# A change to a kernel

A Trainium2 kernel in raw Bass. Each change is traced through the code before it is run; then its result is given, and at the end why.

## The inputs

From the reference program:

~~~python
D_MODEL = 1024
BATCH = 1
SEQ = 1024
DEPTH = 1
CHUNK = 64
D_MIX = D_MODEL
SWA_HEADS = 8
SWA_KV_HEADS = 2
SWA_HEAD_DIM = 64
SWA_GROUP = SWA_HEADS // SWA_KV_HEADS
SWA_WIDTH = SWA_HEADS * SWA_HEAD_DIM
SWA_KV_WIDTH = SWA_KV_HEADS * SWA_HEAD_DIM
WINDOW = 128
WINDOW_CHUNKS = WINDOW // CHUNK
GLA_HEADS = 4
GLA_KEY_DIM = 64
GLA_VAL_DIM = 128
GLA_K_WIDTH = GLA_HEADS * GLA_KEY_DIM
GLA_V_WIDTH = GLA_HEADS * GLA_VAL_DIM
GLA_GATE_RANK = 16
GLA_TAU = 16.0
N_EXPERTS = 32
TOP_K = 4
D_FF_EXPERT = D_MODEL
SWIGLU_LIMIT = 7.0
SWIGLU_ALPHA = 1.702
EXPERT_BLOCK = 128
EPS = 1e-6
IN_SPLITS = (SWA_WIDTH, SWA_KV_WIDTH, SWA_KV_WIDTH, GLA_K_WIDTH, GLA_K_WIDTH, GLA_V_WIDTH, GLA_GATE_RANK, GLA_V_WIDTH)
D_IN_PROJ = sum(IN_SPLITS)
kernel_name = "hymba_gla_swa_sink_moe_adaln_block"
_drawn_inputs = setup_inputs
def setup_inputs(seed: int = 0) -> dict:
    key = jax.random.key(seed)
    ks = jax.random.split(key, 24)
    L, D, E, F = DEPTH, D_MODEL, N_EXPERTS, D_FF_EXPERT
    def nrm(k, shape, scale):
        return jax.random.normal(k, shape, jnp.float32) * scale
    return {
        "x": nrm(ks[0], (BATCH, SEQ, D), 1.0),
        "c": nrm(ks[1], (BATCH, D), 1.0),
        "norm1_g": 1.0 + nrm(ks[2], (L, D), 0.05),
        "w_ada": nrm(ks[3], (L, D, 6 * D), 0.5 * D ** -0.5),
        "b_ada": nrm(ks[4], (L, 6 * D), 0.02),
        "w_in": nrm(ks[5], (L, D, D_IN_PROJ), D ** -0.5),
        "q_norm_g": 1.0 + nrm(ks[6], (L, SWA_HEAD_DIM), 0.05),
        "k_norm_g": 1.0 + nrm(ks[7], (L, SWA_HEAD_DIM), 0.05),
        "sinks": nrm(ks[8], (L, SWA_HEADS), 0.5),
        "w_gla_gate2": nrm(ks[9], (L, GLA_GATE_RANK, GLA_K_WIDTH), GLA_GATE_RANK ** -0.5),
        "b_gla_gate": nrm(ks[10], (L, GLA_K_WIDTH), 0.1),
        "gla_norm_g": 1.0 + nrm(ks[11], (L, GLA_VAL_DIM), 0.05),
        "w_out": nrm(ks[12], (L, D_MIX, D), D_MIX ** -0.5),
        "norm2_g": 1.0 + nrm(ks[13], (L, D), 0.05),
        "w_router": nrm(ks[14], (L, D, E), D ** -0.5),
        "b_router": nrm(ks[15], (L, E), 0.01),
        "w_gate": nrm(ks[16], (L, E, D, F), D ** -0.5),
        "b_gate": nrm(ks[17], (L, E, F), 0.02),
        "w_up": nrm(ks[18], (L, E, D, F), D ** -0.5),
        "b_up": nrm(ks[19], (L, E, F), 0.02),
        "w_down": nrm(ks[20], (L, E, F, D), F ** -0.5),
        "b_down": nrm(ks[21], (L, E, D), 0.02),
    }
def setup_inputs(seed=0):
    import zlib
    import numpy as np
    out = dict(_drawn_inputs(seed))
    spreads = {}
    factors = {'norm1_g': 2.822,
     'q_norm_g': 7.469,
     'k_norm_g': 8.0,
     'sinks': 8.0,
     'b_gla_gate': 4.481,
     'gla_norm_g': 3.776,
     'b_router': 24.985,
     'b_gate': 34.066,
     'b_up': 47.561,
     'b_down': 34.093,
     'norm2_g': 3.872}
    for name, (base, spread) in spreads.items():
        noise = np.random.default_rng([zlib.crc32(name.encode()), seed]).standard_normal(out[name].shape)
        drawn = base * np.exp(spread * noise) if base else spread * noise
        out[name] = __import__('jax').numpy.asarray(drawn.astype(out[name].dtype))
    for name, factor in factors.items():
        out[name] = (out[name] * factor).astype(out[name].dtype)
    return out
~~~

## The kernel

This version passes the check below. Parts that the changes do not touch are left out, as marked.

~~~python
import math
from contextlib import ExitStack
import numpy as np
import concourse.bass as bass
from concourse import mybir
F32 = mybir.dt.float32
F32R = mybir.dt.float32r
I32 = mybir.dt.int32
U32 = mybir.dt.uint32
ALU = mybir.AluOpType
ACT = mybir.ActivationFunctionType
AX_X = mybir.AxisListType.X
P = 128
D = 1024
T = 1024
KT = D // P
NT = T // P
CH = 64
# ... lines 19 to 32 left out
NE, TOPK = 32, 4
LIMIT, ALPHA = 7.0, 1.702
NEG = -1.0e30
CAP = 192
CAP2 = CAP - P
MAXJ = (T - 1) // CAP
MAXOV = (T * TOPK) // CAP
MAIN = NE * CAP
SLOTS = (NE + MAXOV) * CAP
TABLE = SLOTS + CAP
# ... lines 43 to 45 left out
NRAW, NHL = 6, 4
LEAD = 3
assert 8 + LEAD == NCH - 1
POOL_CHUNKS = (1, 4, 7, 10)
ACOLS = 512
NA = 6 * D // ACOLS
EARLY = 5
# ... lines 53 to 60 stand in the diff
def constants():
    u = np.arange(P)[:, None]
    t = np.arange(P)[None, :]
    same = lambda b: (u // b) == (t // b)
    mid = BASE * (t // BASE) + BASE // 2 - 1
    base_q = ((u > mid) & (u <= t)).astype(np.float32) - ((u > t) & (u <= mid)).astype(np.float32)
    e = [base_q, (same(CH) & (u <= t)).astype(np.float32)]
# ... lines 68 to 70 left out
    e += [-base_q, (same(CH) & (u > t)).astype(np.float32)]
# ... lines 72 to 75 left out
    a = np.arange(CH)[:, None]
    j = np.arange(2 * CH)[None, :]
    dist = np.abs(CH + a - j).astype(np.float32)
    alibi = (-slopes[:, None, None] * dist).reshape(QH // 2, P, P).transpose(1, 0, 2)
    parts = {
        "ident": np.eye(P, dtype=np.float32),
        "ones": np.ones((P, P), np.float32),
        "before": (u < t).astype(np.float32),
# ... lines 84 to 87 left out
        "slot0": np.tile(np.arange(NE, dtype=np.float32) * CAP, (P, 1)),
        "over": np.tile(np.repeat(np.arange(MAXOV, dtype=np.float32), NE), (P, 1)),
        "token": (np.arange(NT)[None, :] * P + np.arange(P)[:, None]).astype(np.float32),
# ... lines 91 to 104 left out
class Steps:
    def __init__(self, eng, sem, tile, count):
        self.eng, self.sem, self.base, self.count, self.n = eng, sem, tile * count, count, 0
    def __call__(self, instruction, then_wait=True):
        instruction.then_inc(self.sem, 1)
        self.n += 1
        if then_wait:
            self.eng.wait_ge(self.sem, self.base + self.n)
    def end(self):
        assert self.n == self.count, (self.n, self.count)
def build(nc, a, out):
    ctx = ExitStack()
    with ctx:
        def sem(name):
            return ctx.enter_context(nc.semaphore(name))
        def sb(stack, name, shape, dt=F32):
            return stack.enter_context(nc.sbuf_tensor(name, shape, dt))
# ... lines 122 to 124 left out
        slot_dram = nc.dram_tensor("slot_dram", [TABLE, 1], I32, kind="Internal").ap()
        rows_dram = nc.dram_tensor("rows_dram", [SLOTS, D], F32, kind="Internal").ap()
        tr0, tr1, pj0, pj1, pj2, sa, s_b, gb = [
            ctx.enter_context(nc.psum_tensor(n, [P, 512], F32))
            for n in ("tr0", "tr1", "pj0", "pj1", "pj2", "sa", "s_b", "gb")]
        const = sb(ctx, "const", [P, CONST.shape[1]])
        late = sb(ctx, "late", [P, 8, ACOLS])
        onehot = sb(ctx, "onehot", [P, NT, TOPK, NE])
        weights = sb(ctx, "weights", [P, NT, TOPK])
        slot_all = sb(ctx, "slot_all", [P, NT * TOPK], I32)
        slot_main = sb(ctx, "slot_main", [P, NT * TOPK], I32)
        slot_over = sb(ctx, "slot_over", [P, NT * TOPK], I32)
        w_main = sb(ctx, "w_main", [P, NT * TOPK])
        w_over = sb(ctx, "w_over", [P, NT * TOPK])
        blocks = sb(ctx, "blocks", [1, 3], I32)
        token_i = sb(ctx, "token_i", [P, NT], I32)
        expert_of = sb(ctx, "expert_of", [1, NE + MAXOV], I32)
        wide_of = sb(ctx, "wide_of", [1, NE + MAXOV], I32)
        def cst(name, rows=P):
            at, n = CONST_AT[name]
            return const[0:rows, at:at + n]
        ident = cst("ident")
        mix = ExitStack()
        sh1 = sb(mix, "sh1", [P, D])
        gs1 = sb(mix, "gs1", [P, D])
        g1, sh2, gs2, g2 = [late[:, 2 * i:2 * i + 2, :].rearrange("p a n -> p (a n)") for i in range(4)]
        c_act = sb(mix, "c_act", [P, KT])
# ... lines 152 to 170 left out
        qT = sb(early, "qT", [HD, 2, QH, CH])
        kTw = sb(early, "kTw", [HD, KVH, CH + P])
# ... lines 173 to 207 left out
        w_o = sb(mix, "w_o", [P, KT, D])
        y_in = [sb(mix, f"y_in{i}", [P, KT, P]) for i in range(2)]
        x_res = [sb(mix, f"x_res{i}", [P, D]) for i in range(2)]
        h2 = [sb(mix, f"h2_{i}", [P, D]) for i in range(2)]
        h2T = sb(mix, "h2T", [P, KT, P])
        w_r = sb(mix, "w_r", [P, KT, NE])
        n2_wide = sb(mix, "n2_wide", [P, D])
        br_wide = sb(mix, "br_wide", [P, NE])
        ss2 = sb(mix, "ss2", [P, 2])
        lg = sb(mix, "lg", [P, NE])
        top = sb(mix, "top", [P, 8])
        topi = sb(mix, "topi", [P, 8], U32)
        topf = sb(mix, "topf", [P, 4])
        tope = sb(mix, "tope", [P, 4])
        tops = sb(mix, "tops", [P, 2])
        zero_i = sb(mix, "zero_i", [P, TABLE // P], I32)
        chosen = sb(mix, "chosen", [P, NT, NE])
        prior = sb(mix, "prior", [P, NT + 1, NE])
        slotmap = sb(mix, "slotmap", [P, NT, NE])
        far = sb(mix, "far", [P, NT, NE])
        count = sb(mix, "count", [P, NE])
        more = sb(mix, "more", [P, MAXJ, NE])
        incl = sb(mix, "incl", [P, NE])
# ... lines 231 to 236 stand in the diff
        part_d = ExitStack()
        b_cols = sb(part_d, "b_cols", [P, 3, KT, NE])
        b_now = sb(part_d, "b_now", [P, 3, KT])
        slot_ids = sb(part_d, "slot_ids", [P, 2], I32)
        x_got = sb(part_d, "x_got", [P, 2, D])
        xT = sb(part_d, "xT", [P, KT, 2, CAP], F32R)
        g_sb = sb(part_d, "g_sb", [P, 2, CAP])
        u_sb = sb(part_d, "u_sb", [P, 2, CAP])
        sg_sb = sb(part_d, "sg_sb", [P, 2, CAP])
        av_sb = sb(part_d, "av_sb", [P, 2, CAP])
        actT = sb(part_d, "actT", [P, KT, 2, CAP], F32R)
        yT2 = sb(part_d, "yT2", [P, 4, 2, CAP])
# ... lines 249 to 254 left out
        raw = [sb(part_d, f"raw{i}", [P, KT, WCOLS]) for i in range(NRAW)]
        part_d.close()
        part_e = ExitStack()
        rows = [sb(part_e, f"rows{i}", [P, D]) for i in range(NROWS)]
# ... lines 259 to 292 left out
        wo_filled, x1_steps, x1_ready = sem("wo_filled"), sem("x1_steps"), sem("x1_ready")
        ss2_ready, r2_steps, r2_ready = sem("ss2_ready"), sem("r2_steps"), sem("r2_ready")
        h2_steps, h2_ready = sem("h2_steps"), sem("h2_ready")
        c_stored = [sem(f"c_stored{i}") for i in range(2)]
        h2t_filled, h2t_lo, h2t_hi, lg_filled = sem("h2t_filled"), sem("h2t_lo"), sem("h2t_hi"), sem("lg_filled")
# ... lines 298 to 304 stand in the diff
        hi_ready, lo_dve, lo_pool = sem("hi_ready"), sem("lo_dve"), sem("lo_pool")
        ids_loaded, x_gathered = sem("ids_loaded"), sem("x_gathered")
        xt_filled, xt_hi, xt_lo = sem("xt_filled"), sem("xt_hi"), sem("xt_lo")
        b_now_ready = sem("b_now_ready")
# ... lines 309 to 313 left out
        row_loaded = [sem(f"row_loaded{i}") for i in range(NROWS)]
# ... lines 315 to 318 left out
        block = ctx.enter_context(nc.Block())
        def apart(eng):
            eng.sem_inc(passed, 1)
        @block.sync
        def _(sp):
# ... lines 324 to 327 left out
            for i in range(EARLY):
# ... lines 329 to 333 left out
                if i == 1:
                    sp.dma_start(n1_wide[:], a["norm1_g"].broadcast_to([P, D])).then_inc(norms_loaded, 16)
# ... lines 336 to 340 left out
            sp.dma_start(bg_wide[:], a["b_gla_gate"].broadcast_to([P, GKW])).then_inc(small_loaded, 16)
            sp.dma_start(gn_wide[:], a["gla_norm_g"].broadcast_to([P, GV])).then_inc(small_loaded, 16)
            for half in range(2):
# ... lines 344 to 348 left out
                for chunk in range(2):
                    sp.dma_start(sink[lo:hi, 4 * chunk:4 * chunk + 4],
                                 a["sinks"].rearrange("a (j two) -> a two j", two=2)[:, half, :].broadcast_to([CH, 4]),
                                 allow_slow_non_contiguous=True).then_inc(small_loaded, 16)
            def load_x(n):
                sp.wait_ge(h_steps, n * 6 - 2)
                sp.dma_start(x_in[:], a["x"][0, bass.ds(n * P, P), :]).then_inc(x_loaded, 16)
            def store_y(m):
# ... lines 357 to 359 left out
                sp.dma_start(y_dram[bass.ds(m, 1)].rearrange("a p n -> (a p) n"),
                             yT[:].rearrange("p k t -> p (k t)")).then_inc(y_stored, 16)
            def load_late(j):
                wait(sp, mod_filled, EARLY + j if not isinstance(j, int) or j else 0)
                sp.dma_start(ada_late[:], w_ada[:, :, bass.ds(j * ACOLS + EARLY * ACOLS, ACOLS)]).then_inc(ada_loaded[0], 16)
                sp.dma_start(b_row_late[:], a["b_ada"][:, bass.ds(j * ACOLS + EARLY * ACOLS, ACOLS)]).then_inc(ada_loaded[0], 16)
# ... lines 366 to 368 left out
            with sp.Fori(0, NT - 3) as m:
# ... lines 370 to 378 left out
            sp.dma_start(br_wide[:], a["b_router"].broadcast_to([P, NE])).then_inc(rt_loaded, 16)
            sp.dma_start(n2_wide[:], a["norm2_g"].broadcast_to([P, D])).then_inc(rt_loaded, 16)
            def load_c(t, s):
                sp.dma_start(y_in[s][:].rearrange("p k t -> p (k t)"),
                             y_dram[bass.ds(t, 1)].rearrange("a p n -> (a p) n")).then_inc(yx_loaded[s], 16)
                sp.dma_start(x_res[s][:], a["x"][0, bass.ds(t * P, P), :]).then_inc(yx_loaded[s], 16)
# ... lines 385 to 390 left out
            last_b = [(la_ready, NT), (y_ready, NT), (s0_ready, NT)]
            def load_w(e, b, ci):
                which, c = chunk_of(ci)
                s = ci % NRAW
                g = b * NCH + ci - NRAW + 1
                if not (isinstance(g, int) and g <= 0):
                    wait_split(sp, b, ci - NRAW, g)
                src = w_of[which]
                src = src[bass.ds(e, 1)].rearrange("a (k p) n -> p (a k) n", p=P)
                sp.dma_start(raw[s][:], src[:, :, c * WCOLS:(c + 1) * WCOLS]).then_inc(raw_loaded[s], 16)
            def wait_split(eng, b, ci, g):
                eng.wait_ge(hi_ready, g)
                apart(eng)
                bb, cc = (b, ci) if ci >= 0 else (b - 1, ci + NCH)
                on_pool = sum(1 for x in range(cc + 1) if x in POOL_CHUNKS)
                pool_count = bb * len(POOL_CHUNKS) + on_pool
                dve_count = bb * (NCH - len(POOL_CHUNKS)) + (cc + 1 - on_pool)
                if cc in POOL_CHUNKS:
# ... lines 409 to 419 stand in the diff
                sp.wait_ge(h2_ready, t + 1)
                sp.dma_start(h2_dram[bass.ds(t * P, P), :], h2[s][:]).then_inc(c_stored[s], 16)
            with sp.Fori(0, NT // 2 - 1) as i:
                for s in range(2):
# ... lines 424 to 429 stand in the diff
            for s in range(2):
                sp.wait_ge(c_stored[s], 16 * NT)
            for j, name in enumerate(("b_gate", "b_up", "b_down")):
                sp.dma_start(b_rows[:, j, :], a[name][0]).then_inc(bias_loaded, 16)
            for ci in range(NRAW, NCH):
                load_w(0, 0, ci)
            with sp.Fori(1, NE) as b:
                for ci in range(NCH):
                    load_w(b, b, ci)
            sp.wait_ge(slots_ready, 2)
            further = sp.value_load(blocks[0:1, 1:2], min_val=0, max_val=MAXOV)
            with sp.If(further > 0):
                total = sp.value_load(blocks[0:1, 0:1], min_val=NE + 1, max_val=NE + MAXOV)
                with sp.Fori(NE, total) as b:
                    e = sp.value_load(expert_of[0:1, bass.ds(b, 1)], min_val=0, max_val=NE - 1)
                    for ci in range(NCH):
                        load_w(e, b, ci)
            with sp.Else():
                sp.nop()
# ... lines 449 to 460 left out
            def after_experts():
                n_blocks = sp.value_load(blocks[0:1, 0:1], min_val=NE, max_val=NE + MAXOV)
# ... lines 463 to 465 left out
                apart(sp)
            after_experts()
            with sp.If(further > 0):
# ... lines 469 to 474 left out
            with sp.Else():
# ... lines 476 to 478 left out
            sp.nop()
        @block.gpsimd
        def _(pool):
            for s in range(3):
                pool.wait_ge(mod_taken[s], EARLY_TAKEN[s])
            def norm_in(n):
                st = Steps(pool, h_steps, n, 6)
                st.n = 1
                pool.wait_ge(h_steps, n * 6 + 1)
                apart(pool)
                st(nc.gpsimd.tensor_scalar(ssx[:, 0:1], ssx[:, 0:1], 1.0 / D, EPS, ALU.mult, ALU.add))
                st(nc.gpsimd.tensor_tensor(ssx[:, 1:2], ssx[:, 0:1], cst("minus_half"), ALU.pow))
                apart(pool)
                st(nc.gpsimd.tensor_scalar(h[:], x_in[:], ssx[:, 1:2], None, ALU.mult))
                st(nc.gpsimd.tensor_tensor(h[:], h[:], gs1[:], ALU.mult))
                st(nc.gpsimd.tensor_tensor(h[:], h[:], sh1[:], ALU.add))
                st.end()
            def rq_pow(n):
                st = Steps(pool, rq_steps, n, 1)
                pool.wait_ge(ss_ready, n * 2 + 2)
                apart(pool)
                st(nc.gpsimd.tensor_scalar(rq[:], ssq[:], 1.0 / HD, EPS, ALU.mult, ALU.add))
                nc.gpsimd.tensor_tensor(rq[:], rq[:], cst("minus_half").broadcast_to([P, QH + KVH]), ALU.pow).then_inc(rq_ready, 1)
                st.end()
            def ro_pow(m):
                st = Steps(pool, ro_steps, m, 1)
                pool.wait_ge(so_ready, m + 1)
                apart(pool)
                st(nc.gpsimd.tensor_scalar(ro[:], sso[:], 1.0 / GV, EPS, ALU.mult, ALU.add))
                nc.gpsimd.tensor_tensor(ro[:], ro[:], cst("minus_half").broadcast_to([P, GH]), ALU.pow).then_inc(ro_ready, 1)
# ... lines 509 to 512 left out
            with pool.Fori(0, NT - 2) as m:
# ... lines 514 to 519 left out
            def r2_pow(t):
                st = Steps(pool, r2_steps, t, 1)
                pool.wait_ge(ss2_ready, t + 1)
                apart(pool)
                st(nc.gpsimd.tensor_scalar(ss2[:, 0:1], ss2[:, 0:1], 1.0 / D, EPS, ALU.mult, ALU.add))
                nc.gpsimd.tensor_tensor(ss2[:, 1:2], ss2[:, 0:1], cst("minus_half"), ALU.pow).then_inc(r2_ready, 1)
                st.end()
# ... lines 527 to 541 stand in the diff
                wait(pool, x_gathered, b * 32)
                pool.dma_start(slot_ids[:, 0:1], slot_dram[bass.ds(b * CAP, P), :]).then_inc(ids_loaded, 16)
                pool.dma_start(slot_ids[0:CAP2, 1:2], slot_dram[bass.ds(b * CAP + P, CAP2), :]).then_inc(ids_loaded, 16)
            def gather(b):
                pool.wait_ge(ids_loaded, b * 32 + 32)
                wait(pool, xt_filled, b * 4)
                apart(pool)
                nc.gpsimd.indirect_dma_start(x_got[:, 0, :], None, h2_dram,
                                             bass.IndirectOffsetOnAxis(slot_ids[:, 0:1], 0)).then_inc(x_gathered, 16)
                nc.gpsimd.indirect_dma_start(x_got[0:CAP2, 1, :], None, h2_dram,
                                             bass.IndirectOffsetOnAxis(slot_ids[0:CAP2, 1:2], 0)).then_inc(x_gathered, 16)
            load_ids(0)
# ... lines 554 to 559 stand in the diff
                    pool.wait_ge(hi_ready, b * NCH + ci + 1)
                    nc.gpsimd.tensor_tensor(w_lo[ci % NHL][:], raw[ci % NRAW][:], w_hi[ci % NHL][:].bitcast(F32),
                                            ALU.subtract).then_inc(lo_pool, 1)
                    if i == 0:
                        gather(b + 1)
            further = pool.value_load(blocks[0:1, 1:2], min_val=0, max_val=MAXOV)
# ... lines 566 to 568 left out
            apart(pool)
            def fetch(table, source, first):
                for j in range(NT * TOPK):
                    n = first + j
                    if n >= NROWS:
                        pool.wait_ge(row_used, n - NROWS + 1)
                    nc.gpsimd.indirect_dma_start(rows[n % NROWS][:], None, source,
                                                 bass.IndirectOffsetOnAxis(table[:, j:j + 1], 0)
                                                 ).then_inc(row_loaded[n % NROWS], 16)
            with pool.If(further > 0):
                fetch(slot_over, rows_dram, 0)
                fetch(slot_main, rows_dram[0:MAIN, :], NT * TOPK)
            with pool.Else():
                fetch(slot_main, rows_dram[0:MAIN, :], 0)
            pool.nop()
        @block.scalar
        def _(act):
# ... lines 586 to 610 left out
            def take_q(n):
                act.wait_ge(qk_filled, n + 1)
                wait(act, sc_filled, n)
                nc.scalar.activation(qT[:, :, 0:QH:2, :].rearrange("p c h t -> p h c t"),
                                     tr0[0:HD, :].rearrange("p (h c t) -> p h c t", t=CH, c=2),
                                     ACT.Copy, scale=qk_g[0:HD, 0:1])
                act.wait_ge(k_moved, n + 1)
                nc.scalar.activation(kTw[:, 0, CH:], sa[0:HD, 0:P], ACT.Copy,
# ... lines 619 to 630 left out
            def softplus(n):
                st = Steps(act, zl_steps, n, 1)
# ... lines 633 to 648 left out
            def take_pv(m):
                act.wait_ge(pv_filled, m + 1)
                wait(act, y_stored, m * 16)
                v = sa[0:HD, :].rearrange("p (h q) -> p h q", q=CH)
                nc.scalar.copy(yT[0:HD, 0:4, 0:CH], v[:, 0:QH:2, :])
                nc.scalar.copy(yT[HD:P, 0:4, 0:CH], v[:, 1:QH:2, :]).then_inc(pv_a, 1)
# ... lines 655 to 660 left out
            def take_kg(m):
                act.wait_ge(kg_filled, m + 1)
                for chunk in range(2):
                    rows_of = slice(chunk * CH, (chunk + 1) * CH)
# ... lines 665 to 676 left out
            def take_late(m):
                act.wait_ge(mod_filled, m + EARLY)
                apart(act)
                nc.scalar.copy(late[:, bass.ds(m, 1), :].rearrange("p a n -> p (a n)"), gb[:]).then_inc(mod_taken[0], 1)
# ... lines 681 to 741 left out
            act.wait_ge(slots_ready, 2)
# ... lines 743 to 746 left out
            def high_part(b, ci):
                act.wait_ge(raw_loaded[ci % NRAW], (b * (NCH // NRAW) + ci // NRAW + 1) * 16)
# ... lines 749 to 752 left out
                nc.scalar.copy(w_hi[ci % NHL][:], raw[ci % NRAW][:]).then_inc(hi_ready, 1)
            def x_high(b, q):
                act.wait_ge(xt_filled, b * 4 + q + 1)
                bank = (tr0, tr1)[q % 2]
                nc.scalar.copy(xT[:, 2 * q:2 * q + 2, 0, :],
                               bank[:, 0:2 * CAP].rearrange("p (k t) -> p k t", t=CAP)).then_inc(xt_hi, 1)
# ... lines 759 to 818 left out
            def store_rows(b):
                act.wait_ge(y_taken, b * 2 + 2)
                act.dma_start(rows_dram[bass.ds(b * CAP, P), :], y_out[:, 0, :]).then_inc(rows_stored, 16)
                act.dma_start(rows_dram[bass.ds(b * CAP + P, CAP2), :], y_out[0:CAP2, 1, :]).then_inc(rows_stored, 16)
            further = act.value_load(blocks[0:1, 1:2], min_val=0, max_val=MAXOV)
            with act.If(further > 0):
                for s in range(2):
                    act.wait_ge(c_stored[s], 16 * NT)
                for at_row in range(MAIN, SLOTS, T):
                    n = min(T, SLOTS - at_row)
                    act.dma_start(rows_dram[at_row:at_row + n, :], h2_dram[0:n, :]).then_inc(tail_filled, 16)
                act.wait_ge(tail_filled, 16 * math.ceil((SLOTS - MAIN) / T))
# ... lines 831 to 833 left out
            act.wait_ge(table_cleared, 16)
# ... lines 835 to 852 left out
        def _(dve):
# ... lines 854 to 860 left out
                ins = nc.vector.tensor_scalar(c_wide[:, k, :], cst("ones"), c_act[:, k:k + 1], None, ALU.mult)
# ... lines 862 to 873 left out
            for i in (2, 3):
                half = slice((i - 2) * ACOLS, (i - 1) * ACOLS)
                dve.wait_ge(mod_filled, i + 1)
                nc.vector.scalar_tensor_tensor(gs1[:, half], (pj0, pj1, pj2)[i % 3][:], 1.0, n1_wide[:, half],
                                               ALU.add, ALU.mult).then_inc(mod_taken[i % 3], 1)
# ... lines 879 to 894 left out
            def heads_squared(n):
                dve.wait_ge(sq_squared, n + 1)
                wait(dve, rq_ready, n)
                nc.vector.tensor_reduce(ssq[:, 0:QH], sqs[:, 0:QW].rearrange("p (h d) -> p h d", d=HD),
                                        AX_X, ALU.add).then_inc(ss_ready, 1)
            def keys_squared(n):
                dve.wait_ge(skv_squared, n + 1)
                nc.vector.tensor_reduce(ssq[:, QH:], sqs[:, QW:].rearrange("p (h d) -> p h d", d=HD),
                                        AX_X, ALU.add).then_inc(ss_ready, 1)
# ... lines 904 to 921 left out
            def take_qk(n):
                wait(dve, sc_filled, n)
                nc.vector.tensor_copy(kTw[:, :, 0:CH], kTw[:, :, P:P + CH]).then_inc(k_moved, 1)
# ... lines 925 to 956 left out
            def softmax_max(m):
# ... lines 958 to 965 left out
                nc.vector.tensor_tensor(stat[:, 2, :], sink[:], stat[:, 1, :], ALU.add).then_inc(max_ready, 1)
# ... lines 967 to 976 left out
            def take_pT(m):
                dve.wait_ge(pt_filled, m + 1)
                wait(dve, pv_filled, m)
                nc.vector.tensor_copy(pT[:, 1, :], s_b[:]).then_inc(pt_b, 1)
            def take_pv(m):
                dve.wait_ge(pv_filled, m + 1)
                wait(dve, y_stored, m * 16)
                v = s_b[0:HD, :].rearrange("p (h q) -> p h q", q=CH)
                nc.vector.tensor_copy(yT[0:HD, 0:4, CH:P], v[:, 0:QH:2, :])
                nc.vector.tensor_copy(yT[HD:P, 0:4, CH:P], v[:, 1:QH:2, :]).then_inc(pv_b, 1)
            def decayed(m, c):
# ... lines 988 to 991 left out
                nc.vector.tensor_tensor(qf[:, c], fac[:, 0:5, :],
                                        gqk[:, c, :].unsqueeze(1).broadcast_to([P, 5, P]), ALU.mult)
                nc.vector.tensor_copy(dec[:, c, :], fac[:, 1, CH - 1:P:CH])
                nc.vector.tensor_tensor(kf[:, c], fac[:, 2:7, :],
                                        gqk[:, 2 + c, :].unsqueeze(1).broadcast_to([P, 5, P]),
                                        ALU.mult).then_inc(qkf_ready, 1)
            def scores_within(m, hd):
# ... lines 999 to 1006 left out
                nc.vector.tensor_tensor(sc[:, hd % 2, :], bank[:], cst("mask"), ALU.mult).then_inc(at_masked, 1)
                dve.wait_ge(at_masked, m * 4 + hd + 1)
                nc.vector.tensor_reduce(at[:, hd, :], sc[:, hd % 2, :].rearrange("p (l t) -> p t l", t=P),
                                        AX_X, ALU.add).then_inc(at_ready, 1)
            def state_mid(m):
                dve.wait_ge(dl_filled, m + 1)
                wait(dve, s0_ready, m)
                for c in range(2):
                    ins = nc.vector.scalar_tensor_tensor(s1[:, c, :], s0[:, c, :], dec[:, c, 0:1],
                                                         s_b[:, (2 * c) * GV:(2 * c + 1) * GV], ALU.mult, ALU.add)
                ins.then_inc(s1_ready, 1)
            def state_end(m):
                dve.wait_ge(o_filled, m + 1)
                dve.wait_ge(s1_ready, m + 1)
                for c in range(2):
                    ins = nc.vector.scalar_tensor_tensor(s0[:, c, :], s1[:, c, :], dec[:, c, 1:2],
                                                         s_b[:, (2 * c + 1) * GV:(2 * c + 2) * GV], ALU.mult, ALU.add)
# ... lines 1024 to 1033 left out
            def late_product(j):
                st = Steps(dve, fma_steps, j + 1, KT - 1)
                dve.wait_ge(ada_loaded[0], j * 32 + 32 * (EARLY_TAKEN[0] + 1))
                st(nc.vector.tensor_scalar(ada_late[:, 0, :], ada_late[:, 0, :], c_act[:, 0:1], None, ALU.mult))
                for k in range(1, KT):
                    ins = nc.vector.scalar_tensor_tensor(ada_late[:, 0, :], ada_late[:, k, :], c_act[:, k:k + 1],
                                                         ada_late[:, 0, :], ALU.mult, ALU.add)
# ... lines 1041 to 1084 left out
            with dve.Fori(1, NT - 1) as m:
                mixer_tile(m, True)
                apart(dve)
            mixer_tile(NT - 1, False)
            def residual(t, s):
                st = Steps(dve, x1_steps, t, 1)
# ... lines 1091 to 1097 left out
                nc.vector.tensor_tensor(x_res[s][:], x_res[s][:], h2[s][:], ALU.add).then_inc(x1_ready, 1)
                st.end()
            def norm_out(t, s):
                st = Steps(dve, h2_steps, t, 1)
                dve.wait_ge(r2_ready, t + 1)
                st(nc.vector.scalar_tensor_tensor(h2[s][:], x_res[s][:], ss2[:, 1:2], gs2, ALU.mult, ALU.mult))
                nc.vector.tensor_tensor(h2[s][:], h2[s][:], sh2, ALU.add).then_inc(h2_ready, 1)
                st.end()
            def take_h2T(t):
# ... lines 1107 to 1113 stand in the diff
                apart(dve)
                st(nc.vector.max(top[:], lg[:]))
                wait(dve, tope_ready, t)
                nc.vector.tensor_scalar(topf[:], top[:, 0:4], top[:, 0:1], None, ALU.subtract).then_inc(top_ready, 1)
                st(nc.vector.max_index(topi[:], top[:], lg[:]))
                dve.wait_ge(tope_ready, t + 1)
                st(nc.vector.tensor_copy(topf[:], topi[:, 0:4]))
                st(nc.vector.tensor_tensor(onehot[:, bass.ds(t, 1)].rearrange("p a k e -> p (a k) e"),
                                           topf[:].unsqueeze(2).broadcast_to([P, TOPK, NE]),
                                           cst("experts").unsqueeze(1).broadcast_to([P, TOPK, NE]), ALU.is_equal), False)
# ... lines 1124 to 1132 stand in the diff
            norm_out(0, 0)
            residual(1, 1)
            take_h2T(0)
            norm_out(1, 1)
            choose(0)
            with dve.Fori(1, NT // 2) as i:
                for s in range(2):
                    t = i * 2 + s
# ... lines 1141 to 1156 stand in the diff
            st(nc.vector.tensor_scalar(more[:, 0, :], count[:], float(CAP), None, ALU.is_gt))
            for j in range(1, MAXJ):
                st(nc.vector.scalar_tensor_tensor(more[:, j, :], count[:], float(CAP * (j + 1)), more[:, j - 1, :],
                                                  ALU.is_gt, ALU.add))
            st(nc.vector.tensor_tensor_scan(incl[:], cst("ones")[:, 0:NE], more[:, MAXJ - 1, :], 0.0, ALU.mult, ALU.add))
            st(nc.vector.tensor_tensor(base2[:, 0, :], incl[:], more[:, MAXJ - 1, :], ALU.subtract))
            st(nc.vector.tensor_scalar(base2[:, 0, :], base2[:, 0, :], float(CAP), float((NE - 1) * CAP), ALU.mult, ALU.add))
            st(nc.vector.tensor_tensor(base2[:, 1, :], base2[:, 0, :], cst("slot0"), ALU.subtract))
            st(nc.vector.tensor_scalar(far[:], slotmap[:], float(CAP), None, ALU.is_ge))
            st(nc.vector.tensor_tensor(far[:], far[:], base2[:, 1, :].unsqueeze(1).broadcast_to([P, NT, NE]), ALU.mult))
            st(nc.vector.tensor_tensor(slotmap[:], slotmap[:],
                                       cst("slot0").unsqueeze(1).broadcast_to([P, NT, NE]), ALU.add))
            st(nc.vector.tensor_tensor(slotmap[:], slotmap[:], far[:], ALU.add))
            for t in range(NT):
                st(nc.vector.tensor_tensor(picked[:, t * TOPK:(t + 1) * TOPK, :], onehot[:, t],
                                           slotmap[:, t, :].unsqueeze(1).broadcast_to([P, TOPK, NE]), ALU.mult), t == NT - 1)
            st(nc.vector.tensor_reduce(slotf[:, 0, :], picked[:], AX_X, ALU.add))
            st(nc.vector.tensor_copy(slot_all[:], slotf[:, 0, :]))
            nc.vector.tensor_scalar(slotf[:, 1, :], slotf[:, 0, :], float(MAIN - 1), None, ALU.min).then_inc(slots_ready, 1)
            dve.wait_ge(slots_ready, 1)
            w_all = weights[:].rearrange("p t k -> p (t k)")
            st(nc.vector.tensor_copy(slot_main[:], slotf[:, 1, :]), False)
            st(nc.vector.tensor_scalar(slotf[:, 2, :], slotf[:, 0, :], float(MAIN), None, ALU.is_ge))
# ... lines 1180 to 1183 left out
            for i, more_than in enumerate((NE, 0, NE - 1)):
                st(nc.vector.tensor_scalar(blocks[:, i:i + 1], incl[0:1, NE - 1:NE], float(more_than), None, ALU.add), i == 2)
            st(nc.vector.tensor_scalar(wide_of[:, 0:NE], count[0:1, :], float(WIDTHS[0]), None, ALU.is_gt))
            st(nc.vector.scalar_tensor_tensor(wide_of[:, 0:NE], count[0:1, :], float(WIDTHS[1]), wide_of[:, 0:NE],
                                              ALU.is_gt, ALU.add), False)
            st(nc.vector.memset(wide_of[:, NE:], len(WIDTHS) - 1), False)
            st(nc.vector.tensor_tensor(ovf[:], incl[0:1, :].unsqueeze(1).broadcast_to([1, MAXOV, NE]),
                                       cst("over", 1).rearrange("p (b e) -> p b e", e=NE), ALU.is_le))
            st(nc.vector.tensor_reduce(ovs[:], ovf[:], AX_X, ALU.add))
            st(nc.vector.tensor_scalar(ovs[:], ovs[:], float(NE - 1), None, ALU.min))
            st(nc.vector.tensor_copy(expert_of[:, 0:NE], cst("experts", 1)), False)
            nc.vector.tensor_copy(expert_of[:, NE:], ovs[:]).then_inc(slots_ready, 1)
            dve.wait_ge(slots_ready, 2)
            n_blocks = dve.value_load(blocks[0:1, 0:1], min_val=NE, max_val=NE + MAXOV)
            dve.wait_ge(bias_ready, 1)
            def low_part(b, ci):
# ... lines 1200 to 1202 left out
                nc.vector.tensor_tensor(w_lo[ci % NHL][:], raw[ci % NRAW][:], w_hi[ci % NHL][:].bitcast(F32),
                                        ALU.subtract).then_inc(lo_dve, 1)
            def x_low(b, q):
                dve.wait_ge(xt_hi, b * 4 + q + 1)
                bank = (tr0, tr1)[q % 2]
                nc.vector.tensor_tensor(xT[:, 2 * q:2 * q + 2, 1, :],
                                        bank[:, 0:2 * CAP].rearrange("p (k t) -> p k t", t=CAP),
                                        xT[:, 2 * q:2 * q + 2, 0, :].bitcast(F32), ALU.subtract).then_inc(xt_lo, 1)
            def biases(b):
                e = dve.value_load(expert_of[0:1, bass.ds(b, 1)], min_val=0, max_val=NE - 1)
                nc.vector.tensor_copy(b_now[:], b_cols[:, :, :, bass.ds(e, 1)].rearrange("p j k e -> p j (k e)")
# ... lines 1214 to 1216 left out
            def add_left(b, q, dst):
                dve.wait_ge(up_right, b * 16 + q + 1)
                nc.vector.tensor_tensor(dst, m_banks[q % 4][:, 0:CAP], dst, ALU.add).then_inc(up_taken, 1)
# ... lines 1220 to 1236 left out
            def take_down(b, pair):
                for f in range(2):
# ... lines 1239 to 1241 left out
                    nc.vector.tensor_tensor(dst, m_banks[q % 4][:, 0:CAP], dst, ALU.add).then_inc(down_taken, 1)
# ... lines 1243 to 1276 left out
            with dve.Fori(1, n_blocks) as b:
                last_part(b - 1, b, True)
                first_part(b)
            last = dve.value_load(blocks[0:1, 2:3], min_val=NE - 1, max_val=NE + MAXOV - 1)
            last_part(last, n_blocks, False)
            further = dve.value_load(blocks[0:1, 1:2], min_val=0, max_val=MAXOV)
            dve.wait_ge(rows_stored, n_blocks * 32)
            apart(dve)
            def combine(w, first):
                for t in range(NT):
# ... lines 1287 to 1291 left out
                    for k in range(TOPK):
# ... lines 1293 to 1295 left out
                        dve.wait_ge(row_loaded[j % NROWS], 16 * (j // NROWS + 1))
# ... lines 1297 to 1313 left out
        def _(pe):
            pe.wait_ge(c_wide_ready, 1)
            for i in range(EARLY):
# ... lines 1317 to 1319 left out
                nc.tensor.matmul(bank[:], cst("ones", 1), b_row[i % 3][:], start=True, stop=False)
                if i % 3 == 2:
                    pe.wait_ge(fma_ready, i // 3 + 1)
                    nc.tensor.matmul(bank[:], cst("ones"), fma[:], start=False, stop=True).then_inc(mod_filled, 1)
# ... lines 1324 to 1379 left out
            def forget(n):
                pe.wait_ge(skv_squared, n + 1)
                wait(pe, s0_ready, n)
                nc.tensor.matmul(s_b[:, 0:GKW], glrT[:], w_g2[:], start=True, stop=True).then_inc(z_filled, 1)
# ... lines 1384 to 1410 left out
            def decay_sums(m, c):
# ... lines 1412 to 1414 left out
                nc.tensor.matmul(gb[:], la[:, c * P:(c + 1) * P], cst("steps")[:, 0:512], start=True, stop=True)
                nc.tensor.matmul(tr1[:, 0:3 * P], la[:, c * P:(c + 1) * P], cst("steps")[:, 512:NF * P],
# ... lines 1417 to 1434 left out
            def state_terms(m):
# ... lines 1436 to 1438 left out
                for c in range(2):
                    for chunk in range(2):
                        for hh in range(2):
                            ins = nc.tensor.matmul(
                                s_b[hh * GK:(hh + 1) * GK, (2 * c + chunk) * GV:(2 * c + chunk + 1) * GV],
# ... lines 1444 to 1447 left out
            def linear_out(m):
# ... lines 1449 to 1451 left out
                for hd in (0, 2, 1, 3):
# ... lines 1453 to 1458 left out
                    for chunk, state in enumerate((s0, s1)):
                        ins = nc.tensor.matmul(sa[chunk * CH:(chunk + 1) * CH, col],
                                               qf[lo:lo + GK, c, 1, chunk * CH:(chunk + 1) * CH],
# ... lines 1462 to 1469 left out
            def late_sum(m):
                pe.wait_ge(fma_ready, m + 1)
                pe.wait_ge(at_masked, m * 4)
                nc.tensor.matmul(gb[:], cst("ones", 1), b_row_late[:], start=True, stop=False)
                nc.tensor.matmul(gb[:], cst("ones"), ada_late[:, 0, :], start=False, stop=True).then_inc(mod_filled, 1)
# ... lines 1475 to 1535 left out
            with pe.Fori(1, NT - 1) as m:
                mixer_tile(m, True)
            mixer_tile(NT - 1, False)
            transpose_y(NT - 1)
            def transpose_h2(t, s):
                pe.wait_ge(h2_ready, t + 1)
                for k in range(KT):
# ... lines 1543 to 1548 stand in the diff
                for k in range(KT):
                    ins = nc.tensor.matmul(gb[:, 0:NE], h2T[:, k, :], w_r[:, k, :], start=(k == 0), stop=(k == KT - 1))
                ins.then_inc(lg_filled, 1)
            pe.wait_ge(y_ready, NT)
            pe.wait_ge(yT_ready, NT)
            pe.wait_ge(at_masked, NT * 4)
            for half in range(2):
                project_out(1, 1, half)
            transpose_h2(0, 0)
            with pe.Fori(1, NT // 2) as i:
                for s in range(2):
# ... lines 1560 to 1570 stand in the diff
                             start=False, stop=True)
            nc.tensor.matmul(pj1[:, 0:NE], cst("ones"), prior[:, NT, :], start=True, stop=True).then_inc(rank_filled, 1)
            m_banks = (pj0, pj1, pj2, sa)
            pe.wait_ge(slots_ready, 2)
            pe.wait_ge(bias_loaded, 48)
# ... lines 1576 to 1586 left out
            def transpose_x(b, q):
# ... lines 1588 to 1593 left out
                for kk in range(2):
                    k = 2 * q + kk
                    nc.tensor.transpose(bank[:, kk * CAP:kk * CAP + P], x_got[:, 0, k * P:(k + 1) * P], ident)
                    ins = nc.tensor.transpose(bank[:, kk * CAP + P:(kk + 1) * CAP],
# ... lines 1598 to 1606 left out
            def products(b, ci, moving, width, ks=range(KT)):
                if ks[0] == 0:
                    split_ready(b, ci)
                for f in range(WCOLS // P):
# ... lines 1611 to 1614 left out
                    both = bank[:, 0:2 * CAP].rearrange("p (two t) -> p two t", two=2)[:, :, 0:width]
# ... lines 1616 to 1623 left out
            def transpose_rows(b, pair):
# ... lines 1625 to 1627 left out
                for f in range(2):
                    col = ((pair % 2) * 2 + f) * P
                    nc.tensor.transpose(s_b[:, col:col + P], yT2[:, pair, f, 0:P], ident)
                    ins = nc.tensor.transpose(gb[0:CAP2, col:col + P], yT2[:, pair, f, P:CAP], ident)
                ins.then_inc(yt2_filled, 1)
            def all_products(b, width, before=None):
                for ci in range(8):
                    products(b, ci, xT, width)
                    if ci < 2 and before is not None:
                        transpose_rows(before, 2 + ci)
# ... lines 1638 to 1653 left out
            n_blocks = pe.value_load(blocks[0:1, 0:1], min_val=NE, max_val=NE + MAXOV)
            pe.wait_ge(bias_ready, 1)
            pe.wait_ge(xt_lo, 4)
            all_products(0, CAP)
            with pe.Fori(1, n_blocks) as b:
                pe.wait_ge(xt_lo, b * 4 + 4)
                wide = pe.value_load(wide_of[0:1, bass.ds(b, 1)], min_val=0, max_val=len(WIDTHS) - 1)
                with pe.If(wide > 0):
                    with pe.If(wide > 1):
                        all_products(b, WIDTHS[2], b - 1)
                    with pe.Else():
                        all_products(b, WIDTHS[1], b - 1)
                with pe.Else():
                    all_products(b, WIDTHS[0], b - 1)
            last = pe.value_load(blocks[0:1, 2:3], min_val=NE - 1, max_val=NE + MAXOV - 1)
# ... lines 1669 to 1688 left out
~~~

## The check

Each version is built for the chip and then run in the instruction-level simulator with its race detector on. The run must end, and the outputs must be finite and agree with the reference within bounds. A version can fail by a data race, a semaphore race, a deadlock, NaN or inf, wrong values, a read of memory that it has not written, or a refusal by the build. The simulator fills memory that was never written with NaN and refuses most reads of bytes that still belong to an earlier tile.

## Change 1, to the kernel above

~~~diff
--- before.py
+++ after.py
@@ -53,8 +53,8 @@
 EARLY_TAKEN = [len(range(s, EARLY, 3)) for s in range(3)]
 assert NA - EARLY == NT - 1
 WIDTHS = (136, 160, CAP)
-NROWS = 6
-CHOSEN_AT = 3 + NT
+NROWS = 4
+CHOOSE, PLACE = 8, 6
 assert TABLE % P == 0
 LEVELS = (32, 16, 8)
 BASE = 8
@@ -231,6 +231,11 @@
         base2 = sb(mix, "base2", [P, 2, NE])
         picked = sb(mix, "picked", [P, NT * TOPK, NE])
         slotf = sb(mix, "slotf", [P, 4, NT * TOPK])
+        now = sb(mix, "now", [P, 2, NE])
+        now_picked = sb(mix, "now_picked", [P, TOPK, NE])
+        now_slot = sb(mix, "now_slot", [P, TOPK])
+        now_i = sb(mix, "now_i", [P, TOPK], I32)
+        now_token = sb(mix, "now_token", [P, 1], I32)
         ovf = sb(mix, "ovf", [1, MAXOV, NE])
         ovs = sb(mix, "ovs", [1, MAXOV])
         mix.close()
@@ -298,7 +303,7 @@
         lg_steps, top_ready, tope_ready = sem("lg_steps"), sem("top_ready"), sem("tope_ready")
         table_zero, table_cleared, ct_steps, rank_filled = (
             sem("table_zero"), sem("table_cleared"), sem("ct_steps"), sem("rank_filled"))
-        tail_filled = sem("tail_filled")
+        tail_filled, ranked, slots_now = sem("tail_filled"), sem("ranked"), sem("slots_now")
         slots_ready, table_written = sem("slots_ready"), sem("table_written")
         bias_loaded, bias_filled, bias_ready = sem("bias_loaded"), sem("bias_filled"), sem("bias_ready")
         raw_loaded = [sem(f"raw_loaded{i}") for i in range(NRAW)]
@@ -409,11 +414,7 @@
                     eng.wait_ge(lo_pool, pool_count)
                 else:
                     eng.wait_ge(lo_dve, dve_count)
-            for sm, v in last_b:
-                sp.wait_ge(sm, v)
             sp.wait_ge(y_stored, 16 * NT)
-            for ci in range(NRAW):
-                load_w(0, 0, ci)
             def store_c(t, s):
                 sp.wait_ge(x1_ready, t + 1)
                 sp.dma_start(x1_dram[bass.ds(t * P, P), :], x_res[s][:]).then_inc(c_stored[s], 16)
@@ -424,6 +425,10 @@
                     store_c(i * 2 + s, s)
                     sp.wait_ge(c_stored[s], i * 32 + 32)
                     load_c(i * 2 + s + 2, s)
+            for sm, v in last_b:
+                sp.wait_ge(sm, v)
+            for ci in range(NRAW):
+                load_w(0, 0, ci)
             for s in range(2):
                 store_c(NT - 2 + s, s)
             sp.wait_ge(slots_ready, 1)
@@ -527,15 +532,25 @@
             pool.wait_ge(wo_filled, 1)
             nc.gpsimd.memset(zero_i[:], 0).then_inc(table_zero, 1)
             pool.wait_ge(table_zero, 1)
-            pool.dma_start(slot_dram.rearrange("(p n) a -> p (n a)", p=P), zero_i[:]).then_inc(table_cleared, 16)
-            with pool.Fori(0, NT) as t:
+            table = slot_dram.rearrange("(p n) a -> p (n a)", p=P)
+            pool.dma_start(table[0:CH, :], zero_i[0:CH, :]).then_inc(table_cleared, 16)
+            pool.dma_start(table[CH:, :], zero_i[CH:, :]).then_inc(table_written, 16)
+            pool.wait_ge(table_cleared, 16)
+            pool.wait_ge(table_written, 16)
+            def place(t):
+                pool.wait_ge(slots_now, t + 1)
+                apart(pool)
+                for k in range(TOPK):
+                    nc.gpsimd.indirect_dma_start(slot_dram, bass.IndirectOffsetOnAxis(now_i[:, k:k + 1], 0),
+                                                 now_token[:], None).then_inc(table_written, 16)
+            for t in range(3):
                 r2_pow(t)
-            pool.wait_ge(table_cleared, 16)
-            pool.wait_ge(slots_ready, 1)
-            for j in range(NT * TOPK):
-                nc.gpsimd.indirect_dma_start(slot_dram, bass.IndirectOffsetOnAxis(slot_all[:, j:j + 1], 0),
-                                             token_i[:, j // TOPK:j // TOPK + 1], None).then_inc(table_written, 16)
-            pool.wait_ge(table_written, 16 * NT * TOPK)
+            with pool.Fori(3, NT) as t:
+                r2_pow(t)
+                place(t - 3)
+            for t in range(NT - 3, NT):
+                place(t)
+            pool.wait_ge(table_written, 16 + 16 * NT * TOPK)
             for s in range(2):
                 pool.wait_ge(c_stored[s], 16 * NT)
             def load_ids(b):
@@ -554,6 +569,15 @@
             gather(0)
             pool.wait_ge(slots_ready, 2)
             n_blocks = pool.value_load(blocks[0:1, 0:1], min_val=NE, max_val=NE + MAXOV)
+            further = pool.value_load(blocks[0:1, 1:2], min_val=0, max_val=MAXOV)
+            with pool.If(further > 0):
+                for j in range(NT * TOPK):
+                    nc.gpsimd.indirect_dma_start(slot_dram, bass.IndirectOffsetOnAxis(slot_all[:, j:j + 1], 0),
+                                                 token_i[:, j // TOPK:j // TOPK + 1], None).then_inc(table_written, 16)
+                pool.wait_ge(table_written, 16 + 32 * NT * TOPK)
+                pool.nop()
+            with pool.Else():
+                pool.nop()
             with pool.Fori(0, n_blocks) as b:
                 load_ids(b + 1)
                 for i, ci in enumerate(POOL_CHUNKS):
@@ -1107,7 +1131,7 @@
                 dve.wait_ge(h2t_filled, t + 1)
                 nc.vector.tensor_copy(h2T[:, 4:8, :].rearrange("p k t -> p (k t)"), tr1[:]).then_inc(h2t_hi, 1)
             def choose(t):
-                st = Steps(dve, lg_steps, t, 6)
+                st = Steps(dve, lg_steps, t, CHOOSE + PLACE)
                 dve.wait_ge(lg_filled, t + 1)
                 dve.wait_ge(rt_loaded, 64)
                 st(nc.vector.tensor_tensor(lg[:], gb[:, 0:NE], br_wide[:], ALU.add))
@@ -1124,9 +1148,29 @@
                 st(nc.vector.reciprocal(tops[:, 1:2], tops[:, 0:1]))
                 nc.vector.tensor_scalar(weights[:, bass.ds(t, 1)].rearrange("p a k -> p (a k)"), tope[:],
                                         tops[:, 1:2], None, ALU.mult)
+                st(nc.vector.tensor_reduce(chosen[:, bass.ds(t, 1)].rearrange("p a e -> p (a e)"),
+                                           onehot[:, bass.ds(t, 1)].rearrange("p a k e -> p (a e) k"), AX_X, ALU.add))
+                st(nc.vector.tensor_tensor(prior[:, bass.ds(t + 1, 1)], prior[:, bass.ds(t, 1)],
+                                           chosen[:, bass.ds(t, 1)], ALU.add))
+                assert st.n == CHOOSE
+            def slots_of_tile(t):
+                st = Steps(dve, lg_steps, t, CHOOSE + PLACE)
+                st.n = CHOOSE
+                dve.wait_ge(ranked, t + 1)
+                st(nc.vector.tensor_scalar(now[:, 0, :], s_b[:, 0:NE], float(CAP), float(2 * TABLE), ALU.is_ge, ALU.mult), False)
+                st(nc.vector.tensor_tensor(now[:, 1, :], s_b[:, 0:NE], cst("slot0"), ALU.add))
+                st(nc.vector.tensor_tensor(now[:, 1, :], now[:, 1, :], now[:, 0, :], ALU.add))
+                st(nc.vector.tensor_tensor(now_picked[:], onehot[:, bass.ds(t, 1)].rearrange("p a k e -> p (a k) e"),
+                                           now[:, 1, :].unsqueeze(1).broadcast_to([P, TOPK, NE]), ALU.mult))
+                st(nc.vector.tensor_reduce(now_slot[:], now_picked[:], AX_X, ALU.add))
+                dve.wait_ge(table_written, t * 16 * TOPK + 16)
+                apart(dve)
+                st(nc.vector.tensor_copy(now_token[:], cst("token")[:, bass.ds(t, 1)]), False)
+                nc.vector.tensor_scalar(now_i[:], now_slot[:], float(TABLE - 1), None, ALU.min).then_inc(slots_now, 1)
                 st.end()
             dve.wait_ge(mod_taken[0], EARLY_TAKEN[0] + NT - 1)
             dve.wait_ge(rt_loaded, 64)
+            nc.vector.memset(prior[:, 0, :], 0.0)
             nc.vector.scalar_tensor_tensor(gs2, gs2, 1.0, n2_wide[:], ALU.add, ALU.mult).then_inc(init_ready, 1)
             dve.wait_ge(init_ready, 4)
             residual(0, 0)
@@ -1141,16 +1185,14 @@
                     residual(t, s)
                     take_h2T(t - 1)
                     norm_out(t, s)
+                    slots_of_tile(t - 2)
                     choose(t - 1)
             take_h2T(NT - 1)
+            slots_of_tile(NT - 2)
             choose(NT - 1)
+            slots_of_tile(NT - 1)
             st = Steps(dve, ct_steps, 0, 0)
             st(nc.vector.tensor_copy(token_i[:], cst("token")), False)
-            st(nc.vector.memset(prior[:, 0, :], 0.0), False)
-            st(nc.vector.tensor_reduce(chosen[:], onehot[:].rearrange("p t k e -> p t e k"), AX_X, ALU.add))
-            for t in range(NT):
-                st(nc.vector.tensor_tensor(prior[:, t + 1, :], prior[:, t, :], chosen[:, t, :], ALU.add))
-            assert st.n == CHOSEN_AT
             dve.wait_ge(rank_filled, 1)
             st(nc.vector.tensor_copy(count[:], pj1[:, 0:NE]), False)
             st(nc.vector.tensor_copy(slotmap[:].rearrange("p t e -> p (t e)"), pj0[:, 0:NT * NE]))
@@ -1543,6 +1585,12 @@
                     ins = nc.tensor.transpose((tr0, tr1)[k // 4][:, (k % 4) * P:(k % 4 + 1) * P],
                                               h2[s][:, k * P:(k + 1) * P], ident)
                 ins.then_inc(h2t_filled, 1)
+            def rank(t):
+                pe.wait_ge(lg_steps, t * (CHOOSE + PLACE) + CHOOSE)
+                nc.tensor.matmul(s_b[:, 0:NE], cst("before"), chosen[:, bass.ds(t, 1)].rearrange("p a e -> p (a e)"),
+                                 start=True, stop=False)
+                nc.tensor.matmul(s_b[:, 0:NE], cst("ones"), prior[:, bass.ds(t, 1)].rearrange("p a e -> p (a e)"),
+                                 start=False, stop=True).then_inc(ranked, 1)
             def router(t):
                 pe.wait_ge(h2t_lo, t + 1)
                 pe.wait_ge(h2t_hi, t + 1)
@@ -1560,11 +1608,13 @@
                     project_out(i * 2 + s, s, 0)
                     router(i * 2 + s - 2)
                     project_out(i * 2 + s, s, 1)
+                    rank(i * 2 + s - 2)
                     transpose_h2(i * 2 + s - 1, 1 - s)
             router(NT - 2)
             transpose_h2(NT - 1, 1)
+            rank(NT - 2)
             router(NT - 1)
-            pe.wait_ge(ct_steps, CHOSEN_AT)
+            rank(NT - 1)
             nc.tensor.matmul(pj0[:, 0:NT * NE], cst("before"), chosen[:].rearrange("p t e -> p (t e)"),
                              start=True, stop=False)
             nc.tensor.matmul(pj0[:, 0:NT * NE], cst("ones"), prior[:, 0:NT, :].rearrange("p t e -> p (t e)"),
~~~

### Trace

1. The diff, in order.
- `NROWS` goes from 6 to 4. `CHOSEN_AT` is replaced by `CHOOSE, PLACE = 8, 6`.
- Five new tiles are allocated from `mix`: `now`, `now_picked`, `now_slot`, `now_i`, `now_token`.
- New semaphores are `ranked` and `slots_now`.
- On sync, the `last_b` waits and `load_w(0, 0, 0..5)` move below the store loop.
- On gpsimd, the table clear splits over `table_cleared` and `table_written`. `place(t)` scatters token numbers per tile, and the old 32 scatters move under `further > 0`.
- On vector, `choose` gains two steps, `slots_of_tile` is new, and the memset of `prior[:, 0]` moves earlier.
- On tensor, `rank(t)` writes `s_b`, and the `ct_steps` wait goes.

2. Step counts. `choose` calls `st` for the add, max, max_index, topf copy, onehot and reciprocal, which makes 6. The reduce and the add make 8, matching `assert st.n == CHOOSE`. `slots_of_tile` has `now[0]`, `now[1]`, add, `now_picked`, `now_slot` and `now_token`: 6 calls, so `st.end()` sees 14. The vector order is choose(0), slots(0), choose(1), ..., slots(6), choose(7), slots(7). `lg_steps` therefore runs 8, 14, 22, 28, ..., 106, 112 with no gap. The counts hold.

3. Is `chosen`/`prior` ready for `rank`? `pe.wait_ge(lg_steps, t * 14 + 8)` gives 8 for tile 0, 50 for tile 3 and 106 for tile 7. Step 8 writes `prior[t+1]`, and `prior[t]` came from the previous tile's step 8. `prior[0]` comes from the memset, which precedes the `gs2` instruction whose `init_ready` is waited for. The later `pj0`/`pj1` products read all of `chosen` and `prior` after the wait for 106, which also follows all `residual` reads of the banks. The dropped `ct_steps` wait is covered.

4. Can `rank(t+1)` overwrite `s_b` too early? Its wait needs step 8 of `choose(t+1)`, which follows `slots_of_tile(t)` in the vector stream. Both `s_b` reads are waited for inside that function. Expert-phase writes of `s_b` follow `slots_ready` 2. Each vector instruction has one PSUM input, so the rule in the Trainium skill's PSUM page on a second PSUM input is kept. The banks of `project_out` are left out.

5. Deadlock between gpsimd, vector and tensor? Gpsimd runs r2_pow(0), r2_pow(1), r2_pow(2), then r2_pow(3), place(0), and so on. At t=3 the vector engine needs r2_pow(3), already free, then slots(1) needs `table_written >= 80`, which place(0) supplies after `slots_now` 1 from slots(0). At t=7, slots(5) needs 336 from place(4), issued after r2_pow(7). At the tail, slots(7) needs 464 from place(6). On tensor, rank(0) waits for choose(0), which runs before the loop and needs router(0), issued earlier. No cycle appears.

6. Values. A rank below 192 gives `slot0 + rank`. A rank of 192 or more adds 20736 and is clamped to 10367. On a chip, repeated writes to 10367 leave some token number there; the overflow branch rewrites every real slot before blocks past 0 are loaded. Block 0 has no overflow slot. `table_written` totals are 16 + 512 = 528, then 1040 with overflow, as the waits say. `load_ids(0)` is finished through `ids_loaded` before the rewrite. Numbers stay exact in fp32.

7. Access patterns. `"p a k e -> p (a e) k"` merges a size-1 dim with a mismatched step; `b_cols ... "p j k e -> p j (k e)"` already merges a size-1 dim that way. An int32 output from `tensor_scalar` also occurs for `blocks`. Both look legal.

8. `NROWS = 4`: `fetch` waits `row_used >= n - 3`, and the loaded counts use `NROWS` throughout. The bodies that increment `row_used` are left out. The moved `load_w` calls carry no wait that depends on later sync work.

9. Who may reuse the bytes of the new tiles? `now_i` and `now_token` are allocated from `mix`. `mix.close()` precedes `part_d`, so expert buffers lie over them. The old scatters read `slot_all` and `token_i`, allocated from `ctx`, which nothing overlays. The new scatters read the overlaid tiles asynchronously, so is each read finished before an expert buffer is written?

10. Reads of place(0) to place(6): slots(7) waits `table_written >= 7 * 64 + 16 = 464`, which is the full count, so the vector stream orders them before `slots_ready`. The second half of `zero_i` is ordered the same way. The four DMAs of place(7) are waited for only by gpsimd, at 528. The vector engine runs on to `slots_ready` 1 and 2 without that wait. A DMA's reads count as done by its semaphore, as the Trainium skill's DMA page puts completion.

11. Who writes `part_d` bytes after `slots_ready` alone? Sync loads `b_rows` after `slots_ready` 1. Scalar waits `slots_ready` 2 and `table_cleared` 16, then `high_part` needs only `raw_loaded` for the first `w_hi` buffers. The printed `table_cleared` wait on scalar fits a need to order the gpsimd DMA from `zero_i`, also a `mix` tile, before scalar's overlaid writes; it says nothing of place(7). `xT` is safe, since it follows gather.

12. Do the addresses meet? The offsets rest partly on lines left out. If `early` is closed before `w_o`, the tiles from `sh1` to `slotf` sum to about 85 KB, so `now_i` sits near 86 KB. `part_d` up to `yT2` takes about 48 KB, and the unprinted tiles there include `y_out`, `w_hi` and `w_lo`. An overlay by `w_hi` or `w_lo` is thus likely, though not provable. Vector's `low_part` writes to `w_lo` follow only `hi_ready`, so they are no better ordered.

13. Forecast. Counts, handshakes and arithmetic close. The one open pair is the last tile's scatter DMAs reading `now_i`/`now_token` in `mix` against expert-phase writes to the same bytes, with no wait between them on scalar, vector or sync. A data race is the likeliest failure; the hidden layout and hidden scalar lines leave room for a pass.

Verdict before the run: it fails with a data race (chance of passing: 40 in 100).

### Result

The version failed with a data race.

~~~text
RaceCondition: Single-core race (core 0)
WRITE(w_hi0) without proper synchronization with prior op READ(now_token) that updates table_written to 528, but this WRITE only waited on table_written >= 464. The prior op is SDMA packets on SWDGE queue 0 (qPoolDynamic) engines 0,1,2,3,4,5,6,7,8,9,10,11,12,13,14,15 (#33 on engine 0).
Prior Instruction I-881 :  PL DMACopy out=[dt.int32@slot_dram_set:[[1, 10368], [1, 1]]] in=[dt.int32@now_token_set:[[1, 128], [1, 1]], dt.int32@now_i_set+3:[[4, 128], [1, 1]], R[Pool_last_index_879]] queue=qPoolDynamic mode=Copy oob_is_err=True cce_op=AluOpType.bypass single_packet=False ant_dge_precooked=False  update:S[table_written]+=16
Current Instruction I-1851 : ACT TensorCopy wait:S[raw_loaded0]>=16 out=[dt.float32r@w_hi0_set:[[2048, 128], [1, 2048]]] in=[dt.float32@raw0_set:[[2048, 128], [1, 2048]]]  update:S[hi_ready]++1
~~~

## Trying a fix

Steps 10 and 11 found it: place(7)'s DMA reads `now_token` and carries `table_written` to 528, while the scalar write of `w_hi0` is ordered only past 464, through `slots_of_tile(7)` and `slots_ready`. A vector wait for 528 before the first `slots_ready` increment covers every engine.

~~~diff
--- before.py
+++ after.py
@@ -1215,4 +1215,6 @@
             st(nc.vector.tensor_reduce(slotf[:, 0, :], picked[:], AX_X, ALU.add))
             st(nc.vector.tensor_copy(slot_all[:], slotf[:, 0, :]))
+            dve.wait_ge(table_written, 16 + 16 * NT * TOPK)
+            apart(dve)
             nc.vector.tensor_scalar(slotf[:, 1, :], slotf[:, 0, :], float(MAIN - 1), None, ALU.min).then_inc(slots_ready, 1)
             dve.wait_ge(slots_ready, 1)
~~~

All 33 completions are counted before `slots_ready` 1, so scalar, sync and vector inherit the order for both `now_i` and `now_token`. place(7) needs only `slots_now` 8, given earlier in the vector stream, so no cycle arises. The overflow increments follow `slots_ready` 2 and thus the wait. No tile moves and no space is added. The remaining risk is a fault in left-out lines that this first report hid, such as another overlay. Chance of passing: 82 in 100.

The patched version passed the check.

The pass confirms that the wait for 528 removes the reported race, and shows no second fault; the patched version was not run on a chip. The patch cures the fault. Both tiles stay in `mix` and the per-tile scatters stay. What it gives up is the overlap of `place(7)` with the vector work after the `slot_all` copy. The added `apart(dve)` was not tested alone, so its need is not proven.

## Why change 1 failed

An engine that reuses a DMA's source bytes can take the read as finished once the DMA's full completion count has arrived; that count is the ordering the Trainium skill's DMA page gives a kernel author. The scatters before the change were safe from this reuse without such a wait on vector or scalar, because `slot_all` and `token_i` come from `ctx`, which no expert buffer overlays.

On a chip nothing in the failing version orders the two either: a late read could scatter wrong tokens, though how often is not run.

The trace in hindsight. The forecast was right. Steps 9 and 10 decided it and hold: the new tiles lie in reused bytes, and gpsimd alone awaits the last four DMAs.

Recounted: `lg_steps` 8, 14, ..., 112; `TABLE` 10368; 85,460 bytes for the printed tiles from `sh1` to `slotf`; 48,232 bytes of `part_d` up to `yT2`.

Step 11's scalar path and step 12's overlap rested on left-out lines. The result settles both for `w_hi0` over `now_token`. It names no `w_lo` pair, so that remark stays likely at most. The patched version orders the writes that scalar, vector and sync make after a `slots_ready` wait or increment. The fix's "covers every engine" is too wide: sync issues `load_w(0, 0, ci)` for the six `raw` buffers before its `sp.wait_ge(slots_ready, 1)`, so the new wait does not order those writes. They are free of this race only if no `raw` buffer lies over `now_i` or `now_token`, which left-out allocations decide; the check reported no such race.

To carry over. When a DMA's source or index tile moves into a scope whose bytes are reused later, check that each engine writing a buffer that lies over the tile is ordered, directly or through another engine, after the last DMA that reads the tile, for example by a wait for a count that includes that DMA, not the count before the last batch.
